# A change to a kernel

A Trainium2 kernel in raw Bass. Each change is traced through the code before it is run; then its result is given, and at the end why.

## The inputs

From the reference program:

~~~python
D_MODEL = 1024
BATCH = 1
SEQ = 512
DEPTH = 1
S5_GROUP = 16
S5_WIDTH = D_MODEL // 2
S5_GROUPS = S5_WIDTH // S5_GROUP
S5_STATE = 64
S5_DT_MIN = 0.001
S5_DT_MAX = 0.1
GLA_HEADS = 4
GLA_VAL_WIDTH = D_MODEL // 2
GLA_DV = GLA_VAL_WIDTH // GLA_HEADS
GLA_DK = GLA_DV // 2
GLA_KEY_WIDTH = GLA_HEADS * GLA_DK
GLA_GATE_RANK = 16
GLA_TAU = 16.0
GLA_CHUNK = 64
D_FF = ((8 * D_MODEL // 3 + 255) // 256) * 256
EPS = 1e-6
IN_SIZES = (S5_WIDTH, GLA_KEY_WIDTH, GLA_KEY_WIDTH, GLA_VAL_WIDTH, GLA_VAL_WIDTH,
            GLA_GATE_RANK, D_MODEL, D_MODEL)
IN_COLS = sum(IN_SIZES)
_first_inputs = first_inputs
_narrow_inputs = first_inputs
LRU_WIDTH = D_MODEL * 5 // 4
LRU_HEADS = 10
LRU_HEAD_DIM = LRU_WIDTH // LRU_HEADS
LRU_C = 8.0
LRU_CONV = 4
POOL_WIDTH = D_MODEL
POOL_WINDOWS = (2, 4, 8, 16)
POOL_GROUPS = len(POOL_WINDOWS)
POOL_GROUP_DIM = POOL_WIDTH // POOL_GROUPS
N_BRANCHES = 2
IN_WIDTH = LRU_WIDTH + POOL_WIDTH + N_BRANCHES * D_MODEL
FFN_CONV = 3
def setup_inputs(seed=0):
    out = dict(first_inputs(seed))
    for name, value in second_inputs(seed + 1).items():
        if name != "x":
            out[name + "_2"] = value
    return out
def setup_inputs(seed=0):
    import zlib
    import numpy as np
    out = dict(_drawn_inputs(seed))
    spreads = {}
    factors = {'s5_glu_b': 3.228,
     'g_mix_2': 8.0,
     'w_in_2': 8.0,
     'b_gate_2': 64.0,
     'conv_a_w_2': 64.0,
     'conv_a_b_2': 64.0,
     'wa_f_2': 64.0,
     'ba_f_2': 64.0,
     'wx_f_2': 64.0,
     'bx_f_2': 64.0,
     'lam_f_2': 64.0,
     'wa_b_2': 64.0,
     'ba_b_2': 64.0,
     'wx_b_2': 64.0,
     'bx_b_2': 64.0,
     'lam_b_2': 64.0,
     'w_pool_2': 8.0,
     'b_pool_2': 64.0,
     'pool_scale_2': 8.0,
     'p_a_2': 64.0,
     'p_b_2': 8.0,
     'w_out_2': 8.0,
     'g_ffn_2': 8.0,
     'w_up_2': 8.0,
     'conv_f_w_2': 8.0,
     'conv_f_b_2': 64.0,
     'w_down_2': 8.0}
    for name, (base, spread) in spreads.items():
        noise = np.random.default_rng([zlib.crc32(name.encode()), seed]).standard_normal(out[name].shape)
        drawn = base * np.exp(spread * noise) if base else spread * noise
        out[name] = __import__('jax').numpy.asarray(drawn.astype(out[name].dtype))
    for name, factor in factors.items():
        out[name] = (out[name] * factor).astype(out[name].dtype)
    return out
~~~

## The kernel

This version passes the check below. Parts that the changes do not touch are left out, as marked.

~~~python
import numpy as np
import concourse.bass as bass
from concourse import mybir
from contextlib import ExitStack
F32 = mybir.dt.float32
F32R = mybir.dt.float32r
U32 = mybir.dt.uint32
ALU = mybir.AluOpType
ACT = mybir.ActivationFunctionType
P = 128
S = 512
D = 1024
# ... lines 13 to 40 left out
FIRST_DRIVE = 5
# ... lines 42 to 76 left out
    before = [t.base + t.local for t in tallies]
# ... lines 78 to 89 left out
    before = [t.base + t.local for t in tallies]
# ... lines 91 to 116 left out
def build(nc, A, out):
    ctx = ExitStack()
    with ctx:
# ... lines 120 to 241 left out
        bank = [ctx.enter_context(nc.psum_tensor(f"bank{i}", [P, S], F32)) for i in range(4)]
        xb_all = ctx.enter_context(nc.psum_tensor("xb", [P, 4, S], F32))
# ... lines 244 to 273 left out
        roots_used = sem("roots_used")
        spread = sem("spread")
# ... lines 276 to 299 left out
        read_out = sem("read_out")
# ... lines 301 to 378 left out
        def _(sp):
# ... lines 380 to 417 left out
            def read_to_dram():
                sp.wait_ge(read_ready, STEP5 + 1)
                for m in range(4):
                    at = 2 * STEP5 * P + 2 * S
                    for part in range(2):
                        sp.dma_start(tab_kept[m, :, at + part * S:at + (part + 1) * S].rearrange("p (i n) -> p i n", n=P),
                                     read_all[:, part, 4 * m:4 * m + 4, 1:, :].rearrange("p i k f -> p i (k f)"))\
                            .then_inc(read_out, 16)
# ... lines 426 to 447 left out
            def mixer1(nb):
# ... lines 449 to 463 left out
                for i in range(M1_UNITS):
                    load(nb + i, 0, src[i], src[i].shape[-1])
                    if i == 2:
                        sp.wait_ge(pe_done, nb)
                        sp.wait_ge(drive_out, 16 * 4)
                        sp.wait_ge(read_out, 16 * 8)
# ... lines 470 to 884 left out
        def _(pe):
# ... lines 886 to 911 left out
            def unit_high_first(nb, it, K, M, hi, lo, ready=None, between={}):
# ... lines 913 to 916 left out
                for k in range(K):
                    for job in between.get(k, ()):
# ... lines 919 to 926 left out
                for k in range(K):
                    for job in between.get(K + k, ()):
# ... lines 929 to 933 left out
            def unit(nb, it, K, M, hi, lo, ready=None, between={}):
# ... lines 935 to 938 left out
                for k in range(K):
                    for job in between.get(k, ()):
# ... lines 941 to 1052 left out
            def mixer1(nb):
# ... lines 1054 to 1087 left out
                        for g in range(2):
                            at = ((p % 2) * 2 + g) * P
                            last = pe.transpose(XB[p // 2][:, at:at + P], k_f[:, g, p * P:(p + 1) * P], ident[:, :])
                    last.then_inc(kend_out, 1)
                def head(h):
                    return h // 2, slice(DK * (h % 2), DK * (h % 2) + DK)
                def q_of(h):
                    return eq if h % 2 else q_f
                def scores(p):
                    pe.wait_ge(gla_in, 1)
                    if p:
                        pe.wait_ge(masked, p)
                        pe.wait_ge(roots_used, 1 + p)
                    else:
                        pe.wait_ge(z_act, 4)
                    tok = slice(p * P, (p + 1) * P)
                    for h in range(4):
                        g, rows = head(h)
                        last = pe.matmul(XB[2][:, h * P:(h + 1) * P], ek[:, g, tok], q_of(h)[:, g, tok],
                                         start=True, stop=True)
                    last.then_inc(scores_out, 1)
                def state_steps(p):
                    pe.wait_ge(kend_in, 2)
                    for c in range(2):
                        rows_t = slice(c * CHUNK, (c + 1) * CHUNK)
                        for h in range(4):
                            g, rows = head(h)
                            last = pe.matmul(XB[c][rows, g * P:(g + 1) * P],
                                             kend_t[rows_t, p, g, rows], v_t[rows_t, p, h * DV:(h + 1) * DV],
                                             start=True, stop=True)
                    last.then_inc(dstate_out, 1)
                def outputs(p):
                    pe.wait_ge(masked, p + 1)
                    pe.wait_ge(state_in, p + 1)
                    if p:
                        pe.wait_ge(o_kept, p)
                    o = XB[3].rearrange("p (h q) -> p h q", h=4)
                    for h in range(4):
                        pe.matmul(o[:, h, :], v_t[:, p, h * DV:(h + 1) * DV], s_t[:, p % 2, h, :],
                                  start=h == 0, stop=False)
                    for g in range(2):
                        for c in range(2):
                            tok = slice(p * P + c * CHUNK, p * P + (c + 1) * CHUNK)
                            last = pe.matmul(o[:, 2 * g:2 * g + 2, c * CHUNK:(c + 1) * CHUNK],
                                             st[:, g, 2 * p + c, :], q_heads[:, :, g, tok],
                                             start=False, stop=g == c == 1)
                    last.then_inc(o_out, 1)
                def o_sums(p):
                    pe.wait_ge(o_kept, p + 1)
                    for h in range(4):
                        last = pe.matmul(XB[0][F5 * h:F5 * (h + 1), 2 * P:3 * P], ones[:, 0:F5],
                                         ut[:, 1, h * P:(h + 1) * P], start=True, stop=True)
                    last.then_inc(sums_out, 1)
                def o_spread(p):
                    spread_roots(at=2 * P)
                def drive(m):
                    pe.wait_ge(tab_in[m], 144)
                    pe.wait_ge(s5_back[m], 64)
                    if m == 0:
                        pe.wait_ge(z_neg, 2)
                        pe.wait_ge(ln_out, 1)
                    else:
                        pe.wait_ge(bu_read, m)
                        pe.wait_ge(z_act, m)
                    for part in range(2):
                        for i in range(4):
                            at = (2 * i + part) * P
                            last = pe.matmul(XB[i][:, part * C5:(part + 1) * C5], tab[m][:, at:at + P],
                                             rows5[m][:, i, :], start=True, stop=True)
                    last.then_inc(bu_out, 1)
                def read_out(m):
                    pe.wait_ge(bu_read, m + 1)
                    for i in range(4):
                        pe.matmul(XB[2][:, i * C5:(i + 1) * C5], kw5[m][:, i, :], rows5[m][:, i, :],
                                  start=i == 0, stop=False)
                    pe.wait_ge(state_ready, m + 1)
                    at = 2 * STEP5 * P + 2 * S
                    for part in range(2):
                        for i in range(4):
                            w = tab[m][:, at + part * S + i * P:at + part * S + (i + 1) * P]
# ... lines 1168 to 1181 stand in the diff
                        between[PAIR_FIRST + p + k // KD].setdefault(k % KD, []).append(lambda job=job, p=p: job(p))
                for i in range(M1_UNITS):
                    if M1["v"] <= i < M1["v"] + 2:
                        v_unit(i, between[i])
                    elif i < M1["pgla"]:
                        unit(nb + i, 0, KD, 2, uhi, ulo, u_tile if i == 0 else None, between[i])
                    elif i < M1["glu"]:
                        unit(nb + i, 0, 4, 2, yg_hi, yg_lo, None, between[i])
                    elif i < M1["ps5"]:
                        unit(nb + i, 0, 4, 2, z_hi, z_lo, (lambda k: pe.wait_ge(z_ready, k + 1)))
                    elif i < M1["wout"]:
                        unit(nb + i, 0, 4, 2, ys_hi, ys_lo, (lambda k: pe.wait_ge(ys_ready, k + 1)))
                    else:
                        unit(nb + i, 0, KD, 2, mix_hi_1, mix_lo_1, lambda k: pe.wait_ge(mixed, k + 1))
                    if i == 0:
                        us[0] += KD
            pe.wait_ge(still, 1)
            for _ in range(STILL):
                pe.matmul(XB[0][:, 0:P], zeros[:, :], zeros[:, :], start=True, stop=True)
            pe.wait_ge(const_made, 1)
            def mixer2(nb):
                def head_gates(h):
                    q = h % 2
                    pe.wait_ge(wg_in[q], 16 * (h // 2 + 1))
                    pe.wait_ge(xa_ready, HEADS)
                    if h:
                        pe.wait_ge(lru_gates, h)
                    else:
                        pe.wait_ge(wp_read, 3)
                    for n in range(4):
                        last = pe.matmul(XB[n][:, :], wg[q][:, n, :], xa[:, h, :],
                                         start=True, stop=True)
                    last.then_inc(lru_out, 1)
                def pool_unit(i):
                    s = (nb + i) % 2
                    pe.wait_ge(w_lo, nb + i + 1)
                    pe.wait_ge(evac[s], (nb + i) // 2)
                    for g in range(4):
                        if g == 3:
                            pe.wait_ge(wp_read, 1)
                        for k in range(2):
                            pe.wait_ge(pooled, 2 * g + k + 1)
                            for m in range(2):
                                at = ((2 * g + k) * 2 + m) * P
                                last = product(pool_banks(nb)[g][m][:, :], (whi[s], wlo[s]), slice(at, at + P),
                                               pool_hi[:, 2 * g + k, :], pool_lo[:, 2 * g + k, :], k == 0, k == 1)
                        last.then_inc(wp_out if g < 3 else pe_done, 1)
                between = {i: {} for i in range(M2_UNITS)}
                between[0] = {6: [lambda: sum_squares((acc, acc_2))]}
                between[1] = {2: [lambda: spread_roots(2 * P)]}
                for h in range(HEADS):
                    i, k = head_slot(h)
                    between[i].setdefault(k, []).append(lambda h=h: head_gates(h))
                for i in range(M2_UNITS):
                    name, u = M2_KIND[i]
                    side = between[i]
                    if name in ("ua", "ub", "ga", "gb"):
                        unit(nb + i, 0, KD, 2, uhi, ulo, u_tile if i == 0 else None, side)
                    elif name == "wp":
                        pool_unit(i)
                    elif name == "pb":
                        unit(nb + i, 0, KD, 2, t_hi, t_lo, lambda k: pe.wait_ge(t_ready, k + 1), side)
                    elif name == "pa":
                        unit(nb + i, 0, HEADS, 1, ya_hi, ya_lo, lambda k: pe.wait_ge(ya_ready, k + 1))
                    else:
                        unit(nb + i, 0, KD, 2, mix_hi_2, mix_lo_2, lambda k: pe.wait_ge(mixed, KD + k + 1))
                us[0] += KD
            ffn(0, rooted_first, {0: [build_taps]})
            mixer1(FFN_UNITS)
            nb = FFN_UNITS + M1_UNITS
            ffn(nb)
            mixer2(nb + FFN_UNITS)
            nb += FFN_UNITS + M2_UNITS
            ffn(nb, ends=True)
        @block.vector
        def _(dve):
            steps = Tally(dve_step)
            def then(ins):
                ins.then_inc(dve_step, 1)
                dve.wait_ge(dve_step, steps.step())
# ... lines 1262 to 1807 left out
            def mixer1(nb):
# ... lines 1809 to 1989 left out
                dve.wait_ge(read_out, 16 * 8)
# ... lines 1991 to 2181 left out
~~~

## The check

Each version is built for the chip and then run in the instruction-level simulator with its race detector on. The run must end, and the outputs must be finite and agree with the reference within bounds. A version can fail by a data race, a semaphore race, a deadlock, NaN or inf, wrong values, a read of memory that it has not written, or a refusal by the build. The simulator fills memory that was never written with NaN and refuses most reads of bytes that still belong to an earlier tile. The race detector takes semaphore waits and drains, with what follows from them, as order. Queue order serves between TensorE's matmuls and transposes, except in the row-tile case below; on another engine it does not order a compute instruction's write after an earlier compute instruction's read, whatever the distance. It also counts as data races, when nothing orders them, two engines on one PSUM bank and 32-partition quadrant, reads included; two matmuls from different row tiles of one tiling mode into one bank and quadrant; and two Pool instructions in which different Q7 cores both read or both write the same 16 partitions, the cores being counted from each operand's start partition. A wait on an engine's compute instruction covers its earlier compute instructions. Most reads of SBUF or PSUM bytes last written under another tensor's name are refused, padding included.

## Change 1, to the kernel above

~~~diff
--- before.py
+++ after.py
@@ -1168,14 +1168,14 @@
                             last = pe.matmul(XB[2][:, i * C5:(i + 1) * C5], w,
                                              state5[m % 2][:, part, i, :], start=False, stop=part == 1 and i == 3)
                     last.then_inc(y5_out, 1)
-                gla_slots = (4, scores), (5, state_steps), (7, outputs), (8, o_sums), (11, o_spread)
+                gla_slots = (4, scores), (4, state_steps), (7, outputs), (8, o_sums), (11, o_spread)
                 between = {i: {} for i in range(M1_UNITS)}
                 between[0][5] = [sum_squares]
                 between[0][7] = [lambda: spread_roots(columns=True)]
                 between[1] = {0: [a_low], 4: [a_up]}
                 for m, i in enumerate(DRIVE5):
                     between[i][1 if m else FIRST_DRIVE] = [lambda m=m: drive(m)]
-                    between[i + 1][3] = [lambda m=m: read_out(m)]
+                    between[i + 1][3 if m else FIRST_DRIVE] = [lambda m=m: read_out(m)]
                 between[PAIR_FIRST][0] = [turn_kend]
                 for p in range(PAIRS):
                     for k, job in gla_slots:
~~~

### Trace

1. Hunk, in order.
   - `gla_slots`: `state_steps` goes from slot 5 to slot 4 of unit `PAIR_FIRST + p`. It touches XB[0], XB[1], `kend_t`, `v_t`, `kend_in`, `dstate_out`.
   - `between[i + 1][...]`: `read_out(0)` goes from slot 3 to slot `FIRST_DRIVE` = 5 of unit `DRIVE5[0] + 1`, while m = 1..3 stay at slot 3. It touches XB[2], `bu_read`, `state_ready`, `y5_out`.

2. Does the shared slot lose a job or swap two? The builder line is `.setdefault(k % KD, []).append(lambda job=job, p=p: job(p))`. D = 1024 and P = 128 imply KD = 8, consistent with slots 8 and 11 being carried over. For p = 0 the list at slot 4 becomes [scores(0), state_steps(0)], both bound by defaults. In unit `PAIR_FIRST + 1` the order is o_sums(0) at 0, o_spread(0) at 3, scores(1), state_steps(1) at 4, outputs(1) at 7. For p = 3 it is the same, with o_sums(3) and o_spread(3) in the next unit. The relative order of jobs is unchanged; only the unit's k = 4 products now come after state_steps instead of before.

3. Can state_steps(p) overwrite dstate(p-1) before it is read? It waits only on `pe.wait_ge(kend_in, 2)`. Earlier in the PE stream, outputs(p-1) executes `pe.wait_ge(state_in, p)`. With p = 1 that is state_in 1, with p = 3 state_in 3. The DVE side of state_in is left out, but this wait precedes both old and new positions, so the move removes nothing.

4. Does it collide with readers of the sums or spread roots in XB[0], columns 256 to 384? scores(p), immediately in front, holds `pe.wait_ge(roots_used, 1 + p)` for p = 1..3. At p = 0 it holds `pe.wait_ge(z_act, 4)`, and readers of the turned keys are ahead of `kend_in` 2. Both waits stand before the new position, so no bank reader gains an overlap.

5. Row tiles: c = 0 contracts partitions 0..63 into XB[0], c = 1 contracts 64..127 into XB[1]. These are different banks. The neighbour in front, scores, writes XB[2] with all 128 rows; the neighbour behind is the unit's k = 4 product. Are the unit's outputs in XB? The printed allocation has separate `bank` tensors; the unit body is left out, though outputs, scores and the unit already interleave. The adjacency of scores and state_steps puts no two row tiles into one bank.

6. Are `kend_t` and `v_t` ready one stage sooner? The wait inside state_steps is unchanged. A wait lost in the k = 4 stage would have to sit in `unit`; pair units pass no `ready` in the printed dispatch, since only i == 0 passes `u_tile`. The v writer lines are left out; no printed wait lies between slots 4 and 5.

7. Does read_out(0) at slot 5 replace an entry, since it assigns rather than appends? The only printed slot-5 entries are `between[0][5]` and drive(0) at `between[DRIVE5[0]][5]`. `DRIVE5[0] + 1` is neither 0 nor `DRIVE5[0]`. If `DRIVE5[0]` were 0, drive(0) would already erase sum_squares, so it is at least 1 and a_up in unit 1 stays clear. Pair entries are appended afterwards.

8. Can drive(1) now come first and block? drive(1) waits on `z_act` 1, which by name follows y5 of m = 0. Were it in unit `DRIVE5[0] + 1` at slot 1, it would already precede slot 3, so the passing order requires a later unit. read_out(0) still comes before it. Middle trip m = 2 and last trip m = 3 do not move.

9. Could the delay make a cycle? Between slots 3 and 5 the unit issues its k = 3 and k = 4 products; no printed `ready` wait applies. The unit's `pe_done` follows either slot, so an engine holding for y5_out gets it before the unit ends. If the unit is a `v_unit`, its slot handling is left out and slot 5 there cannot be checked.

10. Is XB[2] safe for the longer interval? read_out writes it with `start=i == 0` after `bu_read` m + 1. Nothing at the intervening slots writes XB[2], and rows5[0], tab[0], kw5[0] are released, if at all, behind y5_out, which moves with the last matmul. The accumulation group stays whole.

11. Weighing: the riskiest new access is state_steps(p) writing XB[0] and XB[1] straight after scores(p). `pe.wait_ge(roots_used, 1 + p)` and the earlier `pe.wait_ge(state_in, p)` close it. The remaining doubt is the unseen `v_unit` slot range. A pass is expected.

Verdict before the run: it passes the check (chance of passing: 88 in 100).

### Result

The version passed the check. It also gave the right result on a Trainium2 chip.

## Why change 1 passed

A near version failed with a data race:

~~~text
PsumBankConflict: PSUM bank conflict (core 0): DVE READ(xb) and the earlier PE WRITE(xb) both use PSUM bank 4, partitions 0-31, and nothing orders them: the earlier instruction is PE instruction #2420 and engine DVE is only synchronized with PE instructions through #2411.
Prior Instruction I-4040 :  PE Matmult out=[dt.float32@xb_set+128:[[2048, 64], [1, 128]]] in=[dt.float32@v_t_128_set+768:[[2048, 64], [1, 128]], dt.float32@kend_t_132_set+384:[[1024, 64], [1, 64]]] start_tensor_calc=True stop_tensor_calc=True tile_size=(64, 64) tile_position=(0, 0) 
[cut]
~~~

From that version to this one:

~~~diff
--- before.py
+++ after.py
@@ -1169,5 +1169,5 @@
                                              state5[m % 2][:, part, i, :], start=False, stop=part == 1 and i == 3)
                     last.then_inc(y5_out, 1)
-                gla_slots = (4, state_steps), (4, scores), (7, outputs), (8, o_sums), (11, o_spread)
+                gla_slots = (4, scores), (4, state_steps), (7, outputs), (8, o_sums), (11, o_spread)
                 between = {i: {} for i in range(M1_UNITS)}
                 between[0][5] = [sum_squares]
~~~

Moving `state_steps` into slot 4 was riskiest for XB[0]. Its c = 0 matmuls write `XB[c][rows, g * P:(g + 1) * P]`, while the previous pair's `o_sums` writes columns 2P to 3P of the same bank; `o_spread` calls `spread_roots(at=2 * P)`, whose body, and so whose bank, is left out. `state_steps` itself waits only on `kend_in`. The guard is in `scores`: `pe.wait_ge(roots_used, 1 + p)`. The list order (4, scores), (4, state_steps) puts that wait in front of the writes on the PE queue.

The near version reversed the two entries. Its message shows the cost. The PE write has out offset 128, `v_t` offset 768 = 512 + 256 and `kend_t` offset 384 = 256 + 128, which is p = 1, h = 2, g = 1, c = 0. DVE was ordered with PE only through #2411, while this write is #2420. The DVE read is not identified further; likely it reads the roots spread for pair 0, which `roots_used` covers. Disjoint columns do not help, because the check's rule, like the Trainium skill's PSUM page, counts bank and quadrant.

The delayed `read_out(0)` still precedes its own `y5_out` increment. It assigns slot 5 of a unit no other printed slot-5 entry uses.

The trace in hindsight. Step 4 decided it: it found `roots_used` 1 + p in `scores`, in front of the new `state_steps` position, and step 11 named it as one of two closing lines, beside the earlier `state_in` wait. The near version's race at p = 1 confirms it. Several steps rest on left-out code: step 4 on which readers precede `kend_in` 2 and on the bank that `spread_roots` writes, step 8 on `z_act` following `y5` "by name" and on DRIVE5, step 9 on `v_unit` and `pe_done`, and step 10 on the release of the S5 buffers. The pass settles, for the simulator, that no job was lost and no cycle arose; the chip run separately gave the right result.

To carry over. When several jobs are put in one slot of an in-order PE stream, check which job carries the wait that protects the others' PSUM banks, and that it stands first in the list; test by bank and quadrant, not by columns.
